# A change to a kernel

A Trainium2 kernel in raw Bass. Each change is traced through the code before it is run; then its result is given, and at the end why.

## The inputs

From the reference program:

~~~python
D_MODEL = 1024
BATCH = 1
SEQ = 512
DEPTH = 2
CHUNK = 64
Q_BLOCK = 128
N_HEADS = 8
QK_NOPE_DIM = 128
QK_ROPE_DIM = 64
V_HEAD_DIM = 128
Q_LORA_RANK = 512
KV_LORA_RANK = 256
ROPE_THETA = 10000.0
MAX_POS_OFFSET = 16384
CONV_WIDTH = 3
D_FF = ((8 * D_MODEL // 3 + 255) // 256) * 256
RMS_EPS = 1e-6
N_MLA_LAYERS = (DEPTH + 1) // 2
N_CONV_LAYERS = DEPTH // 2
MLA_IN_DIM = Q_LORA_RANK + KV_LORA_RANK + QK_ROPE_DIM
kernel_name = "hybrid_mla_shortconv_swiglu_trunk"
_drawn_inputs = setup_inputs
def setup_inputs(seed: int = 0) -> dict:
    key = jax.random.key(seed)
    ks = jax.random.split(key, 24)
    def w(k, shape, fan_in):
        return jax.random.normal(k, shape, jnp.float32) * (fan_in ** -0.5)
    def gain(k, shape):
        return 1.0 + 0.05 * jax.random.normal(k, shape, jnp.float32)
    x = jax.random.normal(ks[0], (BATCH, SEQ, D_MODEL), jnp.float32)
    offset = jax.random.randint(ks[1], (BATCH, 1), 0, MAX_POS_OFFSET, dtype=jnp.int32)
    positions = (offset + jnp.arange(SEQ, dtype=jnp.int32)[None, :]).astype(jnp.int32)
    L_a, L_b = N_MLA_LAYERS, N_CONV_LAYERS
    return {
        "x": x,
        "positions": positions,
        "mla_norm": gain(ks[2], (L_a, D_MODEL)),
        "mla_w_in": w(ks[3], (L_a, D_MODEL, MLA_IN_DIM), D_MODEL),
        "mla_g_cq": gain(ks[4], (L_a, Q_LORA_RANK)),
        "mla_g_ckv": gain(ks[5], (L_a, KV_LORA_RANK)),
        "mla_w_uq": w(ks[6], (L_a, Q_LORA_RANK, N_HEADS * (QK_NOPE_DIM + QK_ROPE_DIM)), Q_LORA_RANK),
        "mla_w_ukv": w(ks[7], (L_a, KV_LORA_RANK, N_HEADS * (QK_NOPE_DIM + V_HEAD_DIM)), KV_LORA_RANK),
        "mla_w_o": w(ks[8], (L_a, N_HEADS * V_HEAD_DIM, D_MODEL), N_HEADS * V_HEAD_DIM),
        "conv_norm": gain(ks[9], (L_b, D_MODEL)),
        "conv_w_in": w(ks[10], (L_b, D_MODEL, 3 * D_MODEL), D_MODEL),
        "conv_w": w(ks[11], (L_b, CONV_WIDTH, D_MODEL), CONV_WIDTH),
        "conv_w_out": w(ks[12], (L_b, D_MODEL, D_MODEL), D_MODEL),
        "ffn_norm": gain(ks[13], (DEPTH, D_MODEL)),
        "ffn_w_gate": w(ks[14], (DEPTH, D_MODEL, D_FF), D_MODEL),
        "ffn_w_up": w(ks[15], (DEPTH, D_MODEL, D_FF), D_MODEL),
        "ffn_w_down": w(ks[16], (DEPTH, D_FF, D_MODEL), D_FF),
        "final_norm": gain(ks[17], (D_MODEL,)),
    }
def setup_inputs(seed=0):
    import zlib
    import numpy as np
    out = dict(_drawn_inputs(seed))
    spreads = {}
    factors = {'mla_norm': 3.256,
     'mla_g_cq': 5.611,
     'mla_g_ckv': 3.639,
     'ffn_norm': 3.196,
     'conv_norm': 4.398}
    for name, (base, spread) in spreads.items():
        noise = np.random.default_rng([zlib.crc32(name.encode()), seed]).standard_normal(out[name].shape)
        drawn = base * np.exp(spread * noise) if base else spread * noise
        out[name] = __import__('jax').numpy.asarray(drawn.astype(out[name].dtype))
    for name, factor in factors.items():
        out[name] = (out[name] * factor).astype(out[name].dtype)
    return out
~~~

## The kernel

This version passes the check below. Parts that the changes do not touch are left out, as marked.

~~~python
from collections import Counter
from contextlib import ExitStack, contextmanager
import math
import numpy as np
import concourse.bass as bass
from concourse import mybir
F32 = mybir.dt.float32
F32R = mybir.dt.float32r
I32 = mybir.dt.int32
ALU = mybir.AluOpType
ACT = mybir.ActivationFunctionType
AX_X = mybir.AxisListType.X
ds = bass.ds
P = 128
SEQ = 512
TOK = SEQ // P
D = 1024
KD = D // P
HEADS, NOPE, ROPE, VDIM = 8, 128, 64, 128
QRANK, KVRANK = 512, 256
KQ, KKV = QRANK // P, KVRANK // P
D_FF = (8 * D // 3 + 255) // 256 * 256
KF = D_FF // P
CONV = 3
EPS = 1e-6
SCALE = 1.0 / math.sqrt(NOPE + ROPE)
HALF = ROPE // 2
SLOT = KD * 2 * P
PAIRS = HEADS // 2
DOWN_K = [range(0, 8), range(8, 16), range(16, KF)]
UQ_N = KQ * 2 * (NOPE + ROPE)
UKV_N = KKV * 2 * (NOPE + VDIM)
KR_N = KD * 2 * ROPE
DOWN_N = [len(ks) * 2 * P for ks in DOWN_K]
DOWN_AHEAD = (DOWN_N * 3)[2:8]
VEC_ROWS = [("mla_norm", KD), ("mla_g_cq", KQ), ("mla_g_ckv", KKV), ("ffn_norm0", KD), ("conv_norm", KD),
            ("ffn_norm1", KD), ("final_norm", KD), ("conv_w", CONV * KD)]
VEC = {}
for _name, _rows in VEC_ROWS:
    VEC[_name] = sum(r for _, r in VEC_ROWS[:len(VEC)])
N_VEC = sum(r for _, r in VEC_ROWS)
FREQ, SIGN, HALF_PI, HEAD_MASK = N_VEC, N_VEC + 1, N_VEC + 2, N_VEC + 3
N_COLS = N_VEC + 5
PT_STEP = 3 * P
QN, QR = 0, 2 * SEQ
KN = QR + SEQ
VV = KN + 2 * SEQ
PT = [VV + TOK * 2 * VDIM, VV + TOK * 2 * VDIM + TOK * PT_STEP + P]
MASK_Q = PT[1] + TOK * PT_STEP + P
MASK_K = MASK_Q + P
MID_TILES = (MASK_K + P) // SEQ
CKV = (HEADS - KKV) * SEQ
PLAIN_ROUNDS = 3
K_PAIRS = KD // 2
HT = SEQ // 2
BLOCK = K_PAIRS * P
X_B11, X_B21, X_B22, X_T1, X_T2, X_T3, X_T4, X_FORMS = range(8)
X_PAIR = X_FORMS * HT
TILE_BYTES = SEQ * 4
SUMS_AT = [0, 6 * TILE_BYTES]
FORMS_AT = 12 * TILE_BYTES
INNER_AT = 40 * TILE_BYTES
INNER_HI_AT = 0
FFN_IN_AT = INNER_AT + 2 * PLAIN_ROUNDS * TILE_BYTES
MIXER_IN_AT = KF * TILE_BYTES
CONV_AT = HEAD_OUT_AT = (0, KD * TILE_BYTES)
SIN_AT, SQ_AT = 16 * TILE_BYTES, 17 * TILE_BYTES
MID_AT = [(38 + i * MID_TILES) * TILE_BYTES for i in range(2)]
ARENA = (38 + 2 * MID_TILES) * TILE_BYTES
PI_BELOW = 3.1415925
ROUND = 1.5 * 2.0 ** 23
FIRST_PIECES = ((0, 0, 256), (0, 256, 512), (0, 512, 1024), (0, 1024, 2048), (1, 0, KR_N))
X_PIECES = ((0, 1), (1, 2), (2, 4), (4, 6), (6, KD))
WARM_UP = 13
MASKED = -float(2.0 ** 93)
Q_BANKS, K_BANKS, V_BANKS, TURNED, HEAD_BANKS = (4, 5, 6), (1, 2), (4, 5), ((7, 0, 7, 0), (7, 0, 6, 0)), (3, 7)
LATENT_BANKS, KEY_BANK, CQ_BANKS = (4, 5), 6, (1, 2, 0, 3)
W_O_BANKS, DOWN_BANKS, CONV_OUT_BANKS = ((4, 5), (2, 6)), ((0, 1), (2, 3)), ((0, 1), (2, 3))
ROUND_USES = dict(b0=6, b1=3, b2=3, b3=3, b4=2, b5=2, b6=2, b7=4)
PROB = [[h * 1280 + x for x in (0, 128, 384, 768)] for h in range(2)]
def two_pi_parts():
    rest, parts = 2 * math.pi, []
    for _ in range(2):
        exponent = math.floor(math.log2(rest))
        unit = 2.0 ** (exponent - 11)
        parts.append(math.floor(rest / unit) * unit)
        rest -= parts[-1]
    return parts + [rest]
class Tally:
    def __init__(self):
        self.base, self.here, self.per, self.i = Counter(), Counter(), {}, None
    def add(self, name, k=1):
        self.here[name] += k
        return self.now(name)
    def now(self, name):
        n = self.base[name] + self.here[name]
        per = self.per.get(name, 0)
        return n if self.i is None or not per else self.i * per + n
    @contextmanager
    def loop(self, engine, rounds, **per):
        self.base, self.here = self.base + self.here, Counter()
        with engine.Fori(0, rounds) as i:
            self.per, self.i = per, i
            yield i
            assert dict(+self.here) == per, (dict(self.here), per)
        self.base += Counter({k: v * rounds for k, v in per.items()})
        self.here, self.per, self.i = Counter(), {}, None
def wait(engine, semaphore, count):
    if not (isinstance(count, int) and count == 0):
        engine.wait_ge(semaphore, count)
def turned_view(t, h, qi):
    c0 = PT[h] + qi * P
    return t[:, c0:c0 + TOK * PT_STEP].rearrange("p (j c) -> p j c", j=TOK)[:, 0:qi + 1, 0:P]
def build(nc, x, head_in, positions, weights_in, out):
    with ExitStack() as ctx:
        def sb(name, cols, dt=F32):
            return ctx.enter_context(nc.sbuf_tensor(name, [P, cols], dt))
        def sem(name):
            return ctx.enter_context(nc.semaphore(name))
        head = sb("head", -(-(N_COLS + KD * SEQ) // 16) * 16)
        vec, xT = head[:, 0:N_COLS], head[:, N_COLS:N_COLS + KD * SEQ]
        arena_at = nc.sbuf_base
        sb("arena", ARENA // 4)
        assert arena_at % 64 == 0 and nc.sbuf_base == arena_at + ARENA
        def placed(name, at, cols, dt=F32R):
            return nc.alloc_sbuf_tensor_at(name, [P, cols], dt, offset=arena_at + at)
        a_hi, a_lo = (placed(n, MIXER_IN_AT + i * KD * TILE_BYTES, KD * SEQ) for i, n in enumerate(("a_hi", "a_lo")))
        f_hi, f_lo = (placed(n, FFN_IN_AT + i * KD * TILE_BYTES, KD * SEQ) for i, n in enumerate(("f_hi", "f_lo")))
        mid_hi, mid_lo = (placed(n, at, MID_TILES * SEQ) for n, at in zip(("mid_hi", "mid_lo"), MID_AT))
        oo_hi, oo_lo = (placed(n, at, HEADS * SEQ) for n, at in zip(("oo_hi", "oo_lo"), HEAD_OUT_AT))
        u_hi, u_lo = (placed(n, at, KD * SEQ) for n, at in zip(("u_hi", "u_lo"), CONV_AT))
        inner, inner_lo = placed("inner", INNER_AT, KF * SEQ, F32), placed("inner_lo", INNER_AT, KF * SEQ)
        inner_hi = placed("inner_hi", INNER_HI_AT, KF * SEQ)
        x_hi, x_lo = (placed(n, FORMS_AT + i * K_PAIRS * X_PAIR * 4, K_PAIRS * X_PAIR) for i, n in enumerate(("x_hi", "x_lo")))
        s_hi, s_lo = ([placed(f"{n}{s}", SUMS_AT[s] + i * 3 * BLOCK * 4, 3 * BLOCK) for s in range(2)]
                      for i, n in enumerate(("s_hi", "s_lo")))
        x_form = [placed(f"x_form{i}", SUMS_AT[i], X_PAIR + HT, F32) for i in range(2)]
        sin, sq = placed("sin", SIN_AT, SEQ, F32), placed("sq", SQ_AT, SEQ, F32)
        raw = [sb(f"raw{s}", SLOT) for s in range(2)]
        w_hi = [sb(f"w_hi{s}", SLOT, F32R) for s in range(2)]
        w_lo = [sb(f"w_lo{s}", SLOT, F32R) for s in range(2)]
        work = sb("work", 6 * SEQ)
        cos = sb("cos", SEQ)
        rstd = sb("rstd", SEQ)
        acc = sb("acc", SEQ)
        ident, ones = sb("ident", P), sb("ones", P)
        row_max, exp_bias, row_sum, row_inv = (sb(n, 8) for n in ("row_max", "exp_bias", "row_sum", "row_inv"))
        numbers = sb("numbers", 9 * TOK + 2)
        (token_rms, token_sum, x_scale, x_scale2, latent_sum, latent_rms, latent_scale, query_sum, query_scale) = (
            numbers[:, k * TOK:(k + 1) * TOK] for k in range(9))
        eps, act_scratch = numbers[:, 9 * TOK:9 * TOK + 1], numbers[:, 9 * TOK + 1:9 * TOK + 2]
        bank = [ctx.enter_context(nc.psum_tensor(f"bank{b}", [P, SEQ], F32)) for b in range(8)]
        A, MID, HEAD_OUT = (a_hi, a_lo), (mid_hi, mid_lo), (oo_hi, oo_lo)
        FFN_IN, CONV_IN, INNER, X = (f_hi, f_lo), (u_hi, u_lo), (inner_hi, inner_lo), (x_hi, x_lo)
        LATENT = tuple(t[:, CKV:CKV + KKV * SEQ] for t in HEAD_OUT)
        def tile(t, m, n=SEQ):
            return t[:, m * SEQ:m * SEQ + n]
        x_tokens = [work[:, j % 3 * D:(j % 3 + 1) * D] for j in range(TOK)]
        query_squares = [acc[:, :], sq[:, :], work[:, 3 * SEQ:4 * SEQ], work[:, 4 * SEQ:5 * SEQ]]
        def piece(t, i):
            s, c0, c1 = FIRST_PIECES[i]
            return t[s][:, c0:c1]
        def final_x(m):
            return raw[m // TOK][:, m % TOK * SEQ:(m % TOK + 1) * SEQ]
        def y_half(j, half):
            return xT[:, j * D + half * SEQ:j * D + (half + 1) * SEQ]
        sums = work[:, 0:3 * BLOCK]
        copies = [[t[:, g * HT:(g + 1) * HT] for t in (work[:, 5 * SEQ:6 * SEQ], acc, cos)] for g in range(2)]
        def gate_half(m, half):
            return work[:, (3 + m) * SEQ + half * HT:(3 + m) * SEQ + (half + 1) * HT]
        def gain(name, m):
            return vec[:, ds(m + VEC[name], 1)] if not isinstance(m, int) else vec[:, VEC[name] + m:VEC[name] + m + 1]
        SWAPPED = ((slice(0, ROPE), slice(ROPE, P)), (slice(ROPE, P), slice(0, ROPE)))
        def tap(t, m):
            return vec[:, VEC["conv_w"] + t * KD + m:VEC["conv_w"] + t * KD + m + 1]
        def turned_bank(h, qi):
            return bank[TURNED[h][qi]][:, 0:(qi + 1) * P].rearrange("p (j c) -> p j c", c=P)
        x_loaded = [sem(f"x_loaded{i}") for i in range(len(X_PIECES))]
        positions_loaded = sem("positions_loaded")
        operands_half_read = sem("operands_half_read")
        raw_loaded = [sem(f"raw_loaded{s}") for s in range(2)]
        piece_loaded = [sem(f"piece_loaded{i}") for i in range(len(FIRST_PIECES))]
        piece_hi = sem("piece_hi")
        piece_split = [sem(f"piece_split{i}") for i in range(len(FIRST_PIECES))]
        tokens_loaded = [sem(f"tokens_loaded{j}") for j in range(TOK)]
        tokens_squared = sem("tokens_squared")
        latent_squared, latent_added = sem("latent_squared"), sem("latent_added")
        hi_split = [sem(f"hi_split{s}") for s in range(2)]
        w_split = [sem(f"w_split{s}") for s in range(2)]
        piece_split[3], piece_split[4] = w_split
        chunk_done = [sem(f"chunk_done{s}") for s in range(2)]
        drained = [sem(f"drained{b}") for b in range(8)]
# ... lines 193 to 235 left out
        def _(sp):
            T = Tally()
            def load_x(i):
                cols = slice(N_COLS + X_PIECES[i][0] * SEQ if i else 0, N_COLS + X_PIECES[i][1] * SEQ)
                sp.dma_start(head[:, cols], head_in[:, cols]).then_inc(x_loaded[i], 16)
            def load(s, c, n=SLOT):
                wait(sp, w_split[s], T.add(f"slot{s}") - 1)
                sp.dma_start(raw[s][:, 0:n].rearrange("p (o n) -> p o n", o=1),
                             weights_in[ds(c, 1), :, 0:n].rearrange("o p n -> p o n")).then_inc(raw_loaded[s], 16)
            def loads(c0, rounds, sizes):
                per = len(sizes)
                with T.loop(sp, rounds, slot0=per // 2, slot1=per // 2) as i:
                    for k, n in enumerate(sizes):
                        load(k % 2, i * per + (c0 + k), n)
                return c0 + rounds * per
            def load_piece(i):
                sl, c0, c1 = FIRST_PIECES[i]
                sp.dma_start(piece(raw, i), weights_in[sl, :, c0:c1]).then_inc(piece_loaded[i], 16)
# ... lines 254 to 266 left out
            for j in range(TOK):
                if j == 3:
                    sp.wait_ge(tokens_squared, 1)
                sp.dma_start(x_tokens[j], x[j * P:(j + 1) * P, :]).then_inc(tokens_loaded[j], 16)
            for c, n in [(3, SLOT), (4, UQ_N), (5, UKV_N)]:
                load(c % 2, c, n)
            c = loads(6, PAIRS - 1, [UQ_N, UKV_N])
            c = loads(c, 2, [SLOT] * 2)
            for layer in range(2):
                c = loads(c, KF // 2, [SLOT] * 2)
                c = loads(c, 2, DOWN_N * 2)
                if layer == 0:
                    c = loads(c, 8, [SLOT] * 2)
            for j in range(TOK - 1):
                sp.wait_ge(left_ready, j + 1)
# ... lines 282 to 288 left out
        def _(pool):
# ... lines 290 to 292 left out
            def do(instruction):
                instruction.then_inc(own, 1)
                n[0] += 1
                pool.wait_ge(own, n[0])
# ... lines 297 to 299 left out
            def add_query_squares(m):
                pool.wait_ge(squared, m + 1)
                if m > 1:
                    pool.wait_ge(query_squares_added, m - 1)
                pool.tensor_tensor(acc[:, :], acc[:, :], query_squares[m], ALU.add).then_inc(query_squares_added, 1)
# ... lines 305 to 313 left out
            for m in range(2, KQ):
                add_query_squares(m)
            def split(s, n=SLOT):
                pool.wait_ge(hi_split[s], T.add(f"slot{s}") - 1)
                pool.tensor_tensor(w_lo[s][:, 0:n], raw[s][:, 0:n], w_hi[s][:, 0:n], ALU.subtract).then_inc(w_split[s], 1)
            T = Tally()
            T.add("slot0", 3)
# ... lines 321 to 329 left out
        def _(pe):
            T = Tally()
            def open_bank(b):
                wait(pe, drained[b], T.add(f"b{b}") - 1)
            def taken(b):
                pe.wait_ge(drained[b], T.now(f"b{b}"))
            def product(o, lhs, rhs, start, stop):
                pe.matmul(o, lhs[0], rhs[0], start=start, stop=False, skip_group_check=True)
                pe.matmul(o, lhs[0], rhs[1], start=False, stop=False, skip_group_check=True)
                return pe.matmul(o, lhs[1], rhs[0], start=False, stop=stop, skip_group_check=True)
            def slot(s, c0):
                return w_hi[s][:, c0:c0 + P], w_lo[s][:, c0:c0 + P]
            def operand(buf, k):
                return tile(buf[0], k), tile(buf[1], k)
            def chunk(s, banks, buf, ks=range(KD), first=True, last=True, ready=None, n0=0):
                pe.wait_ge(w_split[s], T.add(f"slot{s}"))
                if first:
                    for b in banks:
                        open_bank(b)
                k_tiles(s, banks, buf, ks, first, last, ready, n0).then_inc(chunk_done[s], 1)
            def k_tiles(s, banks, buf, ks, first, last, ready=None, n0=0):
                for n, k in enumerate(ks):
                    if ready is not None:
                        pe.wait_ge(operand_ready, ready + k + 1)
                    for m, b in enumerate(banks):
                        mm = product(bank[b][:, :], slot(s, ((n0 + n) * len(banks) + m) * P), operand(buf, k),
                                     first and n == 0, last and n == len(ks) - 1)
                return mm
            def stat(b, tiles):
                if tiles:
                    pe.wait_ge(squares_added, T.add("added", tiles))
                open_bank(b)
                pe.matmul(bank[b][:, :], ones[:, :], acc[:, :], start=True, stop=True).then_inc(stat_summed, 1)
            def token_stat(b, squares):
                open_bank(b)
                for j in range(TOK):
                    mm = pe.matmul(bank[b][:, j:j + 1], squares[:, j * P:(j + 1) * P], ones[:, 0:1], start=True, stop=True)
                mm.then_inc(stat_summed, 1)
            def spread(b, diagonals):
                open_bank(b)
                for j in range(TOK):
                    pe.wait_ge(token_scales, T.add("scales"))
                    mm = pe.matmul(bank[b][:, j * P:(j + 1) * P], ones[:, :], diagonals[:, j * P:(j + 1) * P], start=True, stop=True)
                mm.then_inc(rms_spread, 1)
# ... lines 374 to 378 left out
            for b in LATENT_BANKS:
                open_bank(b)
            for i, (k0, k1) in enumerate(((0, 1), (1, 2), (2, 4), (4, KD))):
                pe.wait_ge(piece_split[i], 1)
                mm = k_tiles(0, LATENT_BANKS, A, range(k0, k1), k0 == 0, k1 == KD, 0, n0=k0)
# ... lines 384 to 403 left out
            def key(s, h):
                b = K_BANKS[h]
                open_bank(b)
                for k in range(KKV):
                    mm = product(bank[b][:, :], slot(s, (k * 4 + h) * P), operand(LATENT, k), k == 0, k == KKV - 1)
                if h == 1:
                    mm.then_inc(keys_done, 1)
                return mm
# ... lines 412 to 424 left out
            def values(s):
                for j in range(TOK):
                    b = V_BANKS[j // 2]
                    if j % 2 == 0:
                        open_bank(b)
                    for k in range(KKV):
                        c = tuple(t[:, k * SEQ + j * P:k * SEQ + (j + 1) * P] for t in LATENT)
                        wv = tuple(t[:, (k * 4 + 2) * P:(k * 4 + 4) * P] for t in (w_hi[s], w_lo[s]))
                        mm = product(bank[b][:, j % 2 * 2 * VDIM:(j % 2 + 1) * 2 * VDIM], c, wv, k == 0, k == KKV - 1)
                mm.then_inc(chunk_done[s], 1)
            def scores():
# ... lines 436 to 438 left out
                for h in range(2):
                    pe.wait_ge(drained[Q_BANKS[h]], queries[h])
                    pe.wait_ge(drained[K_BANKS[h]], keys[h])
                    for qi in range(TOK):
                        L = (qi + 1) * P
# ... lines 444 to 452 left out
            def turn(h, tiles):
                for qi in tiles:
                    pe.wait_ge(probs_ready, T.add("probs"))
                    b = TURNED[h][qi]
                    open_bank(b)
                    for j in range(qi + 1):
                        p0 = PROB[h][qi] + j * P
                        tr = pe.transpose(bank[b][:, j * P:(j + 1) * P], work[:, p0:p0 + P], ident[:, :])
                    tr.then_inc(probs_turned, 1)
                return [(TURNED[h][qi], T.now(f"b{TURNED[h][qi]}")) for qi in tiles]
            def heads(turned, values_taken):
                for b, n in values_taken:
                    pe.wait_ge(drained[b], n)
                for h, o in enumerate(HEAD_BANKS):
                    for b, n in turned[h]:
                        pe.wait_ge(drained[b], n)
                    open_bank(o)
                    for j in range(TOK):
                        v0, p0, n = VV + (j * 2 + h) * VDIM, PT[h] + j * SEQ, SEQ - j * P
                        mm = product(bank[o][:, j * P:], tuple(t[:, v0:v0 + VDIM] for t in MID),
                                     tuple(t[:, p0:p0 + n] for t in MID), j == 0, j == TOK - 1)
                    mm.then_inc(head_done, 1)
# ... lines 475 to 507 left out
            def output(s, m, ks):
                b = W_O_BANKS[s][m]
                if ks[0] == 0:
                    open_bank(b)
                for k in ks:
                    mm = product(bank[b][:, :], slot(s, (k * 2 + m) * P), operand(HEAD_OUT, k), k == 0, k == HEADS - 1)
                return mm
# ... lines 515 to 537 left out
            def winograd(s, b0):
                p, q, r, t = b0, b0 + 1, b0 + 2, b0 + 3
                def block_product(b, weights, block, form, start):
                    for k in range(K_PAIRS):
                        c, n = block * BLOCK + k * P, k * X_PAIR + form * HT
                        mm = product(bank[b][:, 0:HT], tuple(w[:, c:c + P] for w in weights),
                                     tuple(x[:, n:n + HT] for x in X), start and k == 0, k == K_PAIRS - 1)
                    return mm
                blocks, block_sums = (w_hi[s], w_lo[s]), (s_hi[s], s_lo[s])
                pe.wait_ge(w_split[s], T.add(f"slot{s}"))
                for b in range(b0, b0 + 4):
# ... lines 549 to 560 left out
            def ffn(made):
                for f in range(PLAIN_ROUNDS):
                    chunk(0, [0, 1], FFN_IN, ready=None if f else made)
                    if f == 0:
# ... lines 565 to 567 left out
                pe.wait_ge(x_split, T.add("x", K_PAIRS))
                with T.loop(pe, KF // 2 - PLAIN_ROUNDS, slot0=1, slot1=1, sums0=1, sums1=1, copied=6,
                            b0=1, b1=1, b2=1, b3=1, b4=1, b5=1, b6=1, b7=1):
                    winograd(0, 0)
                    winograd(1, 4)
                with T.loop(pe, 2, slot0=3, slot1=3, b0=1, b1=1, b2=1, b3=1):
                    for c in range(6):
# ... lines 575 to 577 left out
                        else:
                            pe.wait_ge(w_split[c % 2], T.add(f"slot{c % 2}"))
                            for m, b in enumerate(banks):
                                for n, k in enumerate(ks):
                                    if c < 3 and m == 0:
                                        pe.wait_ge(operand_ready, made + k + 1)
                                    mm = product(bank[b][:, :], slot(c % 2, (n * 2 + m) * P), operand(INNER, k), False, k == KF - 1)
                                mm.then_inc((tile_summed, chunk_done[c % 2])[m], 1)
                return made + KF
            made = ffn(made)
            for c in range(12):
# ... lines 589 to 614 left out
        def _(act):
            T = Tally()
            def split(s, n=SLOT):
                k = T.add(f"slot{s}")
                act.wait_ge(raw_loaded[s], (k - 1) * 16)
                act.wait_ge(chunk_done[s], k - 1)
                act.activation(w_hi[s][:, 0:n], raw[s][:, 0:n], ACT.Copy).then_inc(hi_split[s], 1)
            def rms(b, width):
                act.wait_ge(stat_summed, T.add("stat"))
                act.activation(bank[b][:, :], bank[b][:, :], ACT.Sqrt, bias=eps[:, 0:1], scale=1.0 / width).then_inc(rms_done, 1)
            def token_rms_of(b, width):
                act.wait_ge(stat_summed, T.add("stat"))
                act.activation(token_rms[:, :], bank[b][:, 0:TOK], ACT.Sqrt, bias=eps[:, 0:1], scale=1.0 / width).then_inc(drained[b], 1)
            def take(dst, src, scale=1.0):
                act.activation(dst, src, ACT.Copy, scale=scale).then_inc(hi_taken, 1)
            def square(src, dst, ring):
                if ring:
                    wait(act, squares_added, max(0, T.add("added") - ring))
                act.activation(dst, src, ACT.Square).then_inc(squared, 1)
            def banks_used(uses):
                for b, n in uses.items():
                    T.add(b, n)
            def square_drained(b, src, dst, ring):
                act.wait_ge(drained[b], T.add(f"b{b}"))
                square(src, dst, ring)
            def take_x(ms):
                for m in ms:
                    for i, (m0, _) in enumerate(X_PIECES):
                        if m == m0:
                            act.wait_ge(x_loaded[i], 16)
                    take(tile(a_hi, m), tile(xT, m), gain("mla_norm", m))
            def first_split(i):
                act.wait_ge(piece_loaded[i], 16)
                act.activation(piece(w_hi, i), piece(raw, i), ACT.Copy).then_inc(piece_hi, 1)
            def idle_sqrt():
                act.activation(act_scratch[:, :], eps[:, :], ACT.Sqrt)
# ... lines 651 to 684 left out
            idle_sqrt()
            for t, b in enumerate(LATENT_BANKS):
                act.wait_ge(drained[b], T.add(f"b{b}"))
                take(tile(LATENT[0], t), tile(work, KQ + t))
# ... lines 689 to 691 left out
            def query_latents(ms):
                for m in ms:
                    take(tile(a_hi, m), bank[CQ_BANKS[m]][:, :], gain("mla_g_cq", m))
# ... lines 695 to 709 left out
            def keys():
                act.wait_ge(keys_done, T.add("keys"))
                for h, b in enumerate(K_BANKS):
                    take(tile(mid_hi[:, KN:], h), bank[b][:, :])
            def queries(s):
                for h in range(2):
                    if h == 0:
                        act.wait_ge(first_query_done, T.add("query"))
                    else:
                        act.wait_ge(chunk_done[s], T.now(f"slot{s}"))
                    take(tile(mid_hi[:, QN:], h), bank[Q_BANKS[h]][:, :])
            def values(s):
                act.wait_ge(chunk_done[s], T.now(f"slot{s}"))
                for h, b in enumerate(V_BANKS):
                    take(tile(mid_hi[:, VV:], h), bank[b][:, :])
            def exps(h):
                for qi in range(TOK):
                    act.wait_ge(max_ready, T.add("max"))
                    k, L = h * TOK + qi, (qi + 1) * P
                    act.activation(work[:, PROB[h][qi]:PROB[h][qi] + L], bank[qi][:, 0:L], ACT.Exp, bias=exp_bias[:, k:k + 1],
                                   scale=query_scale[:, qi:qi + 1], accum_out=row_sum[:, k:k + 1]).then_inc(drained[qi], 1)
            def normalised(h):
                for qi in range(TOK):
                    act.wait_ge(inverse_ready, T.add("inverse"))
                    k, pr = h * TOK + qi, work[:, PROB[h][qi]:PROB[h][qi] + (qi + 1) * P]
                    act.activation(pr, pr, ACT.Copy, scale=row_inv[:, k:k + 1]).then_inc(probs_ready, 1)
            def turned(h, tiles):
                for qi in tiles:
                    act.wait_ge(probs_turned, T.add("turned"))
                    take(turned_view(mid_hi, h, qi), turned_bank(h, qi))
            def rotary_queries():
                act.wait_ge(rotated, T.add("rotated"))
                for h in range(2):
                    take(tile(MID[h][:, QR:], 0), tile(work, 5))
# ... lines 744 to 775 left out
            def residuals(banks, per, sizes, last=False):
                chunks = KD // 2 * per
                for c in range(chunks):
                    pair = c // per
                    if not last or c < chunks - 2:
                        split(c % 2, sizes[c % len(sizes)])
                    if c % per == per - 1:
                        for h, b in enumerate(banks[pair % len(banks)]):
                            square_drained(b, tile(xT, 2 * pair + h), tile(work, 4 + h), 2)
            def silu(m, b):
                act.wait_ge(drained[b], T.add(f"b{b}"))
                act.activation(tile(work, 3 + m), tile(work, 3 + m), ACT.Silu).then_inc(silu_done, 1)
            def x_hi_of(k):
                act.wait_ge(x_formed, T.add("x"))
                act.activation(x_hi[:, k * X_PAIR:(k + 1) * X_PAIR], x_form[k % 2][:, 0:X_PAIR], ACT.Copy).then_inc(x_hi_made, 1)
            def blocks_hi(s):
                k = T.add(f"slot{s}")
                act.wait_ge(formed[s], T.add(f"formed{s}"))
                act.wait_ge(chunk_done[s], k - 1)
                act.activation(w_hi[s][:, :], raw[s][:, :], ACT.Copy).then_inc(hi_split[s], 1)
            def sums_hi_of(s):
                act.activation(s_hi[s][:, :], sums, ACT.Copy).then_inc(sums_hi[s], 1)
            def copy(g, n):
                b = 4 * g + (n == 5)
                act.wait_ge(product_done[n], T.add(f"p{n}"))
                act.activation(copies[g][(1, 5, 6).index(n)], bank[b][:, 0:HT], ACT.Copy).then_inc(product_copied, 1)
            def copy_last(g):
                act.wait_ge(drained[4 * g + 2], T.add(f"b{4 * g + 2}"))
                act.wait_ge(chunk_done[g], T.now(f"slot{g}"))
                act.activation(copies[g][0], bank[4 * g][:, 0:HT], ACT.Copy).then_inc(drained[4 * g], 1)
                T.add(f"b{4 * g}")
            def inner_his(ms, ready):
                for m in ms:
                    if m >= 2 * PLAIN_ROUNDS:
                        act.wait_ge(inner_ready, ready + m + 1)
                    take(tile(inner_hi, m), tile(inner, m))
            def gate():
                blocks_hi(1)
                copy(0, 1)
                sums_hi_of(1)
                copy(0, 5)
                copy(0, 6)
                copy_last(0)
            def ffn(layer):
                idle_sqrt()
                rms(4, D)
                for f in range(PLAIN_ROUNDS):
                    if f < PLAIN_ROUNDS - 1:
                        split(0)
                    act.wait_ge(drained[1], T.add("b1"))
                    for m in range(2):
                        act.activation(tile(work, 3 + m), tile(work, 3 + m), ACT.Silu).then_inc(silu_done, 1)
                    if f < PLAIN_ROUNDS - 1:
                        x_hi_of(2 * f)
                        split(1)
                        x_hi_of(2 * f + 1)
                    else:
                        blocks_hi(0)
                        sums_hi_of(0)
                banks_used(dict(b0=PLAIN_ROUNDS, b2=PLAIN_ROUNDS, b3=PLAIN_ROUNDS, b4=1))
                rest = KF // 2 - PLAIN_ROUNDS
                with T.loop(act, rest - 1, slot0=1, slot1=1, formed0=1, formed1=1, p1=2, p5=2, p6=2, b0=1, b1=1, b2=1, b3=1, b4=1, b6=1):
                    gate()
# ... lines 839 to 851 left out
                silu(1, 3)
                ready = layer * (KF - 2 * PLAIN_ROUNDS) - 2 * PLAIN_ROUNDS
                inner_his(range(2), ready)
                copy(1, 6)
# ... lines 856 to 858 left out
                split(1)
                inner_his(range(12, KF), ready)
                banks_used({f"b{b}": rest for b in (5, 7)})
                residuals(DOWN_BANKS, 3, DOWN_AHEAD, layer == 1)
            residuals(W_O_BANKS, 1, [SLOT])
            ffn(0)
            for c in range(12):
# ... lines 866 to 873 left out
            banks_used(dict(b0=4, b1=4, b2=4, b3=4, b6=1))
            residuals(CONV_OUT_BANKS, 1, [SLOT])
            ffn(1)
            token_rms_of(3, D)
# ... lines 878 to 882 left out
        def _(v):
            T = Tally()
            def do(instruction):
                instruction.then_inc(step, 1)
                T.add("step")
            def settle():
                v.wait_ge(step, T.now("step"))
            def drain(b, instruction):
                instruction.then_inc(drained[b], 1)
                T.add(f"b{b}")
            def ready(instruction):
                instruction.then_inc(operand_ready, 1)
                T.add("operand")
            def all_ready():
                v.wait_ge(operand_ready, T.now("operand"))
            def landed(*banks):
                for b in banks:
                    v.wait_ge(drained[b], T.now(f"b{b}"))
            def done(s):
                v.wait_ge(chunk_done[s], T.now(f"slot{s}"))
            def split(s, n=SLOT):
                v.wait_ge(hi_split[s], T.add(f"slot{s}") - 1)
                v.tensor_tensor(w_lo[s][:, 0:n], raw[s][:, 0:n], w_hi[s][:, 0:n], ALU.subtract).then_inc(w_split[s], 1)
            def at(t, m):
                return t[:, ds(m * SEQ, SEQ)]
            def normed(name, ms):
                hi, rest = A if name == "conv_norm" else FFN_IN
                for m in ms:
                    do(v.tensor_scalar(at(hi, m), at(xT, m), gain(name, m), None, ALU.mult))
                settle()
                for m in ms:
                    ready(v.scalar_tensor_tensor(at(rest, m), at(xT, m), gain(name, m), at(hi, m).bitcast(F32),
                                                 ALU.mult, ALU.subtract))
            def clear_acc():
                wait(v, squares_added, T.now("added"))
                do(v.memset(acc[:, :], 0.0))
                settle()
            def add_squares(buffers):
                for buf in buffers:
                    wait(v, squares_added, T.now("added"))
                    v.wait_ge(squared, T.add("squared"))
                    T.add("added")
                    v.tensor_tensor(acc[:, :], acc[:, :], buf, ALU.add).then_inc(squares_added, 1)
            def inverse_rms(b):
                v.wait_ge(rms_done, T.add("rms"))
                drain(b, v.reciprocal(rstd[:, :], bank[b][:, :]))
                landed(b)
            def scaled(m, b):
                drain(b, v.tensor_tensor(tile(work, m), bank[b][:, :], rstd[:, :], ALU.mult))
            def taken():
                v.wait_ge(hi_taken, T.add("taken"))
            def lo(dst, src, hi):
                return v.tensor_tensor(dst, src, hi, ALU.subtract)
            def rotate(dst, tmp, src, b=None):
                do(v.tensor_tensor(dst, src, cos[:, :], ALU.mult))
                for to, of in SWAPPED:
                    part = v.tensor_tensor(tmp[to, :], src[of, :], sin[of, :], ALU.mult)
                    if to.start and b is not None:
                        drain(b, part)
                        landed(b)
                    else:
                        do(part)
                settle()
                v.tensor_tensor(dst, dst, tmp, ALU.add).then_inc(rotated, 1)
                T.add("rotated")
            def diagonals(dst, scale):
                for j in range(TOK):
                    v.tensor_scalar(dst[:, j * P:(j + 1) * P], ident[:, :], scale[:, j:j + 1], None, ALU.mult).then_inc(token_scales, 1)
            def small(instruction):
                do(instruction)
                settle()
# ... lines 954 to 960 left out
            def first_split(i):
                v.wait_ge(piece_hi, i + 1)
                v.tensor_tensor(piece(w_lo, i), piece(raw, i), piece(w_hi, i), ALU.subtract).then_inc(piece_split[i], 1)
            def x_rest(ms):
                for m in ms:
                    taken()
                    ready(v.scalar_tensor_tensor(tile(a_lo, m), tile(xT, m), gain("mla_norm", m), tile(a_hi, m).bitcast(F32),
                                                 ALU.mult, ALU.subtract))
# ... lines 969 to 980 left out
            def less_turns(unit):
                do(v.tensor_scalar(turns, angle, 1.0 / (2 * math.pi * unit), ROUND, ALU.mult, ALU.add))
                settle()
                do(v.tensor_scalar(turns, turns, ROUND, None, ALU.subtract))
                settle()
                for part in two_pi_parts():
                    do(v.scalar_tensor_tensor(angle, turns, -part * unit, angle, ALU.mult, ALU.add))
                    settle()
# ... lines 989 to 1011 left out
            v.wait_ge(drained[7], T.add("b7"))
            for t, b in enumerate(LATENT_BANKS):
                drain(b, v.scalar_tensor_tensor(tile(work, KQ + t), bank[b][:, :], gain("mla_g_ckv", t), sq[:, :], ALU.mult, ALU.mult))
            v.wait_ge(drained[0], T.add("b0"))
# ... lines 1016 to 1019 left out
            split(0, UQ_N)
            for m, b in enumerate(CQ_BANKS):
                taken()
                drain(b, v.scalar_tensor_tensor(tile(a_lo, m), bank[b][:, :], gain("mla_g_cq", m), tile(a_hi, m).bitcast(F32),
                                                ALU.mult, ALU.subtract))
            T.add("squared", KQ)
            def keys():
                for h, b in enumerate(K_BANKS):
                    taken()
                    drain(b, lo(tile(mid_lo[:, KN:], h), bank[b][:, :], tile(mid_hi[:, KN:], h)))
            def queries():
                for h in range(2):
                    b = Q_BANKS[h]
                    taken()
                    drain(b, lo(tile(mid_lo[:, QN:], h), bank[b][:, :], tile(mid_hi[:, QN:], h)))
            def rotate_queries():
                v.wait_ge(rotary_done, T.add("rope"))
                rotate(tile(work, 5), sq[:, :], bank[Q_BANKS[2]][:, :], b=Q_BANKS[2])
            def rotary_queries():
                taken()
                taken()
                rest = sq[:, :]
                do(lo(rest, tile(work, 5), tile(mid_hi[:, QR:], 0)))
                settle()
                for h in range(2):
                    for half in (0, ROPE):
                        own_dims, other = (slice(half + g * HALF, half + (g + 1) * HALF) for g in (h, 1 - h))
                        ins = v.tensor_copy(tile(MID[h][:, QR:], 0)[other, :], rest[own_dims, :])
                ins.then_inc(rope_ready, 1)
            def values():
                for h, b in enumerate(V_BANKS):
                    taken()
                    drain(b, lo(tile(mid_lo[:, VV:], h), bank[b][:, :], tile(mid_hi[:, VV:], h)))
            def row_maxima(h):
                for qi in range(TOK):
                    k, L = h * TOK + qi, (qi + 1) * P
                    v.wait_ge(scores_done, T.add("scores"))
                    do(v.tensor_reduce(row_max[:, k:k + 1], bank[qi][:, 0:L], AX_X, ALU.max))
                    settle()
                    v.tensor_scalar(exp_bias[:, k:k + 1], row_max[:, k:k + 1], query_scale[:, qi:qi + 1], -1.0,
                                    ALU.mult, ALU.mult).then_inc(max_ready, 1)
            def inverse_sums(h):
                for qi in range(TOK):
                    k = h * TOK + qi
                    v.wait_ge(drained[qi], T.add(f"b{qi}"))
                    v.reciprocal(row_inv[:, k:k + 1], row_sum[:, k:k + 1]).then_inc(inverse_ready, 1)
            def turned(h, tiles):
                for qi in tiles:
                    taken()
                    drain(TURNED[h][qi], lo(turned_view(mid_lo, h, qi), turned_bank(h, qi), turned_view(mid_hi, h, qi)))
            def heads(o):
                for h, b in enumerate(HEAD_BANKS):
                    v.wait_ge(head_done, T.add("heads"))
                    do(v.tensor_copy(HEAD_OUT[0][:, ds(o + h * SEQ, SEQ)], bank[b][:, :]))
                settle()
                for h, b in enumerate(HEAD_BANKS):
                    hi_t, lo_t = (t[:, ds(o + h * SEQ, SEQ)] for t in HEAD_OUT)
                    drain(b, lo(lo_t, bank[b][:, :], hi_t))
            def key_take():
                taken()
                lo(tile(work, 2), tile(work, 1), tile(a_hi, KQ + KKV)).then_inc(key_rest, 1)
# ... lines 1081 to 1120 left out
            def add_result(b, m):
                drain(b, v.tensor_tensor(at(xT, m), bank[b][:, :], at(xT, m), ALU.add))
            def next_operands(banks, ms, name):
                landed(*banks)
                if name:
                    normed(name, ms)
                add_squares([tile(work, 4), tile(work, 5)])
            def conv_out():
                with T.loop(v, 2, slot0=1, slot1=1, b0=1, b1=1, b2=1, b3=1, step=4, squared=4, added=4, operand=4) as i:
                    for s in range(2):
                        banks, ms = (2 * s, 2 * s + 1), [i * 4 + (2 * s + k) for k in range(2)]
                        done(s)
                        for b, m in zip(banks, ms):
                            add_result(b, m)
                        next_operands(banks, ms, "ffn_norm1")
                        split(s)
            def forms(s):
                blocks = [raw[s][:, k * BLOCK:(k + 1) * BLOCK] for k in range(4)]
                s1, s2, s4 = (sums[:, k * BLOCK:(k + 1) * BLOCK] for k in range(3))
                a21, a11, a12, a22 = blocks
                v.wait_ge(raw_loaded[s], T.now(f"slot{s}") * 16)
                wait(v, sums_split[1 - s], T.now(f"sums{1 - s}"))
                do(v.tensor_tensor(s1, a21, a22, ALU.add))
                settle()
                do(v.tensor_tensor(s2, s1, a11, ALU.subtract))
                do(v.tensor_tensor(a21, a11, a21, ALU.subtract))
                settle()
                v.tensor_tensor(s4, a12, s2, ALU.subtract).then_inc(formed[s], 1)
            def forms_split(s):
                v.wait_ge(hi_split[s], T.add(f"slot{s}") - 1)
                v.tensor_tensor(w_lo[s][:, :], raw[s][:, :], w_hi[s][:, :], ALU.subtract).then_inc(w_split[s], 1)
                v.wait_ge(sums_hi[s], T.add(f"sums{s}"))
                v.tensor_tensor(s_lo[s][:, :], sums, s_hi[s][:, :], ALU.subtract).then_inc(sums_split[s], 1)
            def x_forms(name, k):
                buf = x_form[k % 2]
                def form(n):
                    return buf[:, n * HT:(n + 1) * HT]
# ... lines 1158 to 1172 left out
            def x_forms_split(k):
                v.wait_ge(x_hi_made, T.add("x"))
                cols = slice(k * X_PAIR, (k + 1) * X_PAIR)
                v.tensor_tensor(x_lo[:, cols], x_form[k % 2][:, 0:X_PAIR], x_hi[:, cols], ALU.subtract).then_inc(x_split, 1)
            def plain_round(f, name):
                done(0)
# ... lines 1179 to 1184 left out
                if f > 0:
                    x_forms_split(2 * f - 1)
                if f < PLAIN_ROUNDS - 1:
                    split(0)
                    x_forms(name, 2 * f)
# ... lines 1190 to 1194 left out
                settle()
                if f == PLAIN_ROUNDS - 1:
                    forms_split(0)
                    forms(1)
                done(1)
                for b in range(2):
                    drain(2 + b, v.tensor_tensor(tile(inner, 2 * f + b), bank[2 + b][:, :], tile(work, 3 + b), ALU.mult))
                if f < PLAIN_ROUNDS - 1:
                    x_forms_split(2 * f)
                    split(1)
                    x_forms(name, 2 * f + 1)
            def top_left(g, dst):
                v.wait_ge(product_copied, T.add("copied"))
                v.wait_ge(product_done[2], T.add("p2"))
                drain(4 * g + 2, v.tensor_tensor(dst(0, 0), bank[4 * g + 2][:, 0:HT], copies[g][0], ALU.add))
            def top_right(g, dst):
                v.wait_ge(product_copied, T.add("copied", 2))
                v.wait_ge(product_done[3], T.add("p3"))
                drain(4 * g + 1, v.tensor_tensor(dst(0, 1), bank[4 * g + 1][:, 0:HT], copies[g][2], ALU.add))
            def bottom(g, dst):
                done(g)
                v.wait_ge(drained[4 * g], T.add(f"b{4 * g}"))
                do(v.tensor_tensor(dst(1, 1), copies[g][0], copies[g][1], ALU.add))
                drain(4 * g + 3, v.tensor_tensor(dst(1, 0), bank[4 * g + 3][:, 0:HT], copies[g][0], ALU.add))
            def inner_product(f, m, banks):
                landed(*banks)
                v.wait_ge(silu_done, T.add("silu"))
                t = at(inner, f + m)
                v.tensor_tensor(t, t, tile(work, 3 + m), ALU.mult).then_inc(inner_ready, 1)
                T.add("inner")
            def winograd_round(f, last=False):
                def up_half(m, half):
                    return inner[:, ds(f * SEQ + (m * SEQ + half * HT), HT)]
# ... lines 1228 to 1248 left out
            def inner_operands(f, w):
                for b in range(2):
                    do(v.tensor_copy(at(u_hi, f + b), tile(work, w + b)))
                settle()
                for b in range(2):
                    ready(lo(at(u_lo, f + b), tile(work, w + b), at(u_hi, f + b)))
            def inner_rests(ms):
                for m in ms:
                    taken()
                    ready(lo(tile(inner_lo, m), tile(inner, m), tile(inner_hi, m)))
            def ffn(norm, name):
                for f in range(PLAIN_ROUNDS):
                    plain_round(f, norm)
                with T.loop(v, KF // 2 - PLAIN_ROUNDS - 1, slot0=1, slot1=1, sums0=1, sums1=1, copied=6, p2=2, p3=2, silu=2,
# ... lines 1263 to 1269 left out
                def weigh(ms):
                    for m in ms:
                        v.tensor_scalar(final_x(m), tile(xT, m), gain("final_norm", m), None, ALU.mult).then_inc(weighted, 1)
# ... lines 1273 to 1356 left out
            for j in range(TOK):
                v.wait_ge(tokens_turned, TOK + j + 1)
                v.tensor_scalar(y_half(j, 0), bank[j][:, :], query_scale[:, j:j + 1], None, ALU.mult).then_inc(left_ready, 1)
def columns(w, cols):
    return w.reshape(-1, P, w.shape[1])[:, :, cols].transpose(1, 0, 2).reshape(P, -1)
def block_order(chunk):
    a = chunk.reshape(P, K_PAIRS, 2, 2, P)
    return np.concatenate([a[:, :, k, m].reshape(P, -1) for k, m in ((0, 1), (0, 0), (1, 0), (1, 1))], axis=1)
def weight_stream(w):
    def span(c0, n=2 * P):
        return list(range(c0, c0 + n))
# ... lines 1368 to 1373 left out
    def pair(weight, h, parts):
        return columns(weight, [c for at, n in parts for g in (h, h + 1) for c in span(g * sum(n for _, n in parts) + at, n)])
# ... lines 1376 to 1395 left out
def kernel(**inputs):
# ... lines 1397 to 1406 left out
    constants = np.stack([np.tile(freq, P // HALF), np.repeat([1, -1], P // 2), np.full(P, math.pi / 2),
                          np.tile(np.repeat([1, 0], HALF), 2), np.tile(np.repeat([0, 1], HALF), 2)])
# ... lines 1409 to 1417 left out
    args = {n: nc.dram_tensor(n, a.shape, mybir.dt.from_np(a.dtype), kind="ExternalInput").ap() for n, a in arrays.items()}
    out = nc.dram_tensor("out", (SEQ, D), F32, kind="ExternalOutput").ap()
# ... lines 1420 to 1423 left out
~~~

## The check

Each version is built for the chip and then run in the instruction-level simulator with its race detector on. The run must end, and the outputs must be finite and agree with the reference within bounds. A version can fail by a data race, a semaphore race, a deadlock, NaN or inf, wrong values, a read of memory that it has not written, or a refusal by the build. The simulator fills memory that was never written with NaN and refuses most reads of bytes that still belong to an earlier tile. The race detector takes semaphore waits and drains, with what follows from them, as order. Queue order serves between TensorE's matmuls and transposes, except in the row-tile case below; on another engine it does not order a compute instruction's write after an earlier compute instruction's read, whatever the distance. It also counts as data races, when nothing orders them, two engines on one PSUM bank and 32-partition quadrant, reads included; two matmuls from different row tiles of one tiling mode into one bank and quadrant; and two Pool instructions in which different Q7 cores both read or both write the same 16 partitions, the cores being counted from each operand's start partition. A wait on an engine's compute instruction covers its earlier compute instructions. Most reads of SBUF or PSUM bytes last written under another tensor's name are refused, padding included.

## Change 1, to the kernel above

~~~diff
--- before.py
+++ after.py
@@ -57,16 +57,20 @@
 X_B11, X_B21, X_B22, X_T1, X_T2, X_T3, X_T4, X_FORMS = range(8)
 X_PAIR = X_FORMS * HT
 TILE_BYTES = SEQ * 4
-SUMS_AT = [0, 6 * TILE_BYTES]
-FORMS_AT = 12 * TILE_BYTES
-INNER_AT = 40 * TILE_BYTES
+LINE = 64
+SLOT_OFF = (4, 2)
+SUMS_AT = [16, 6 * TILE_BYTES + 48]
+FORMS_AT = 12 * TILE_BYTES + LINE + 0
+INNER_AT = 40 * TILE_BYTES + 2 * LINE
 INNER_HI_AT = 0
-FFN_IN_AT = INNER_AT + 2 * PLAIN_ROUNDS * TILE_BYTES
-MIXER_IN_AT = KF * TILE_BYTES
-CONV_AT = HEAD_OUT_AT = (0, KD * TILE_BYTES)
+FFN_IN_AT = INNER_AT + 2 * PLAIN_ROUNDS * TILE_BYTES + 0
+MIXER_IN_AT = KF * TILE_BYTES + LINE + 32
+HEAD_OUT_AT = (0, KD * TILE_BYTES)
+CONV_AT = (16, KD * TILE_BYTES + 16)
+NUMBERS_AT = 18 * TILE_BYTES
 SIN_AT, SQ_AT = 16 * TILE_BYTES, 17 * TILE_BYTES
-MID_AT = [(38 + i * MID_TILES) * TILE_BYTES for i in range(2)]
-ARENA = (38 + 2 * MID_TILES) * TILE_BYTES
+MID_AT = [(38 + i * MID_TILES) * TILE_BYTES + 2 * LINE for i in range(2)]
+ARENA = (38 + 2 * MID_TILES) * TILE_BYTES + 2 * LINE
 PI_BELOW = 3.1415925
 ROUND = 1.5 * 2.0 ** 23
 FIRST_PIECES = ((0, 0, 256), (0, 256, 512), (0, 512, 1024), (0, 1024, 2048), (1, 0, KR_N))
@@ -123,7 +127,8 @@
         sb("arena", ARENA // 4)
         assert arena_at % 64 == 0 and nc.sbuf_base == arena_at + ARENA
         def placed(name, at, cols, dt=F32R):
-            return nc.alloc_sbuf_tensor_at(name, [P, cols], dt, offset=arena_at + at)
+            off = at % 32
+            return nc.alloc_sbuf_tensor_at(name, [P, cols + off // 4], dt, offset=arena_at + at - off)[:, off // 4:off // 4 + cols]
         a_hi, a_lo = (placed(n, MIXER_IN_AT + i * KD * TILE_BYTES, KD * SEQ) for i, n in enumerate(("a_hi", "a_lo")))
         f_hi, f_lo = (placed(n, FFN_IN_AT + i * KD * TILE_BYTES, KD * SEQ) for i, n in enumerate(("f_hi", "f_lo")))
         mid_hi, mid_lo = (placed(n, at, MID_TILES * SEQ) for n, at in zip(("mid_hi", "mid_lo"), MID_AT))
@@ -137,14 +142,14 @@
         x_form = [placed(f"x_form{i}", SUMS_AT[i], X_PAIR + HT, F32) for i in range(2)]
         sin, sq = placed("sin", SIN_AT, SEQ, F32), placed("sq", SQ_AT, SEQ, F32)
         raw = [sb(f"raw{s}", SLOT) for s in range(2)]
-        w_hi = [sb(f"w_hi{s}", SLOT, F32R) for s in range(2)]
-        w_lo = [sb(f"w_lo{s}", SLOT, F32R) for s in range(2)]
+        w_hi, w_lo = ([sb(f"{n}{s}", SLOT + LINE // 4, F32R)[:, off:off + SLOT] for s, off in enumerate(SLOT_OFF)] for n in ("w_hi", "w_lo"))
         work = sb("work", 6 * SEQ)
         cos = sb("cos", SEQ)
         rstd = sb("rstd", SEQ)
         acc = sb("acc", SEQ)
         ident, ones = sb("ident", P), sb("ones", P)
-        row_max, exp_bias, row_sum, row_inv = (sb(n, 8) for n in ("row_max", "exp_bias", "row_sum", "row_inv"))
+        row_max, exp_bias, row_sum, row_inv = (placed(n, NUMBERS_AT + 32 * i, 8, F32)
+                                               for i, n in enumerate(("row_max", "exp_bias", "row_sum", "row_inv")))
         numbers = sb("numbers", 9 * TOK + 2)
         (token_rms, token_sum, x_scale, x_scale2, latent_sum, latent_rms, latent_scale, query_sum, query_scale) = (
             numbers[:, k * TOK:(k + 1) * TOK] for k in range(9))
~~~

### Trace

1. The diff, hunk by hunk (T = TILE_BYTES = 2048 bytes; offsets are from arena_at).
- Constants: SUMS_AT = [16, 12336]; FORMS_AT = 12T+64 = 24640; INNER_AT = 40T+128 = 82048; FFN_IN_AT = 46T+128; MIXER_IN_AT = 22T+96 = 45152; CONV_AT = (16, 16400); HEAD_OUT_AT, SIN_AT, SQ_AT, INNER_HI_AT unchanged; NUMBERS_AT = 18T = 36864; MID_AT and ARENA grow by 128.
- `placed`: allocates at `at - at % 32` with `off // 4` leading pad columns and returns a slice.
- `w_hi`, `w_lo`: 16 extra columns each, views shifted by 4 elements (slot 0) and 2 elements (slot 1).
- `row_max, exp_bias, row_sum, row_inv`: moved from their own tensors into the arena at 36864 + 32·i.
No semaphore, bank or instruction is added or removed.

2. MID_TILES. QR = 1024, KN = 1536, VV = 2560, PT[0] = 3584, PT[1] = 3584+1536+128 = 5248, MASK_Q = 6912, MASK_K = 7040, (7040+128)/512 = 14. So mid_hi = [38T+128, 52T+128), mid_lo = [52T+128, 66T+128), ARENA = 66T+128 = 135296.

3. Space, per partition. Before: head 4160 columns (N_VEC 70, N_COLS 75, 4171 rounded up to 4176) = 16704; arena 135168; raw 16384; w_hi and w_lo 32768; work 12288; cos, rstd, acc 6144; ident and ones 1024; row tensors 128; numbers 152 (160 padded). Sum: 220768. That exceeds the 208 KiB (212992) that the Trainium skill's "SBUF — State Buffer" gives with the descriptor scratch reserved, and the kernel passes, so the scratch is smaller or absent here; the `bass` set-up lines are left out. Growth: arena +128, four slots +256, row tensors −128, net +256 bytes, total 221024 against 229376 active. The moving of the row tensors suggests a tight budget, but the exact limit cannot be formed from the printed lines.

4. Alignment. Every offset passed to `alloc_sbuf_tensor_at` is a multiple of 32 since arena_at % 64 == 0. The views start at 16 or 8 bytes past that, multiples of 4. The same skill page requires only element-size alignment for operands. For float32r matmul operands beyond that, the Trainium skill does not say. The tokens `[:, :]`, `[:, c0:c1]`, `ds`, `.bitcast` and `.rearrange` now act on APs; `LATENT` and `mid_hi[:, KN:]` already sliced views, and dim 0 still steps one row.

5. FFN phase: do live neighbours overlap? s_hi[0] = [16, 6160), s_lo[0] = [6160, 12304) with pad from 6144 (6160 % 32 = 16), s_hi[1] = [12336, 18480) with pad from 12320, s_lo[1] = [18480, 24624) with pad from 18464. x_hi = [24640, 24640+28672 = 53312), x_lo = [53312, 81984). inner starts at 82048 and ends at 62T+128; f_hi, f_lo = [46T+128, 62T+128), the same relation to inner as before. x_form[0] = [16, 8208), x_form[1] = [12336, 20528). The data ranges of s_hi, s_lo, x_hi, x_lo and inner are disjoint. The pad of s_lo[0], [6144, 6160), covers the last 16 data bytes of s_hi[0]; no instruction names pad columns, since `s_lo[s][:, :]` is the slice. Those bytes are written as s_hi0 by `sums_hi_of` and read as s_hi0 by `block_product`, so the name rule holds.

6. Down projection. inner_hi = [0, 22T = 45056); inner_lo aliases inner as before. `inner_his(range(2))` overwrites [0, 4096), which is s_hi[0] both before and after. Tile boundaries against the sums shift by at most 64 bytes: tile 6 ([12288, 14336)) now also covers s_lo[0]'s tail, tile 12 ([24576, ...)) s_lo[1]'s tail. Question: could a tile be written while its new neighbour is still read? s_lo[0] is finished before slot 1's products, and tile 6 already covered s_hi[1]. Tile 12 already covered x_hi, read by the same last `winograd(1, 4)` products, and `inner_his(range(12, KF))` comes after `split(1)`, which waits `chunk_done[1]`. Closed. Tiles 2 to 11 are written in lines left out.

7. Conv phase. a_hi = [45152, 61536), a_lo = [61536, 77920); `normed("conv_norm")` writes them while inner_hi (ends 45056) and inner_lo (starts 82048) are read: disjoint. u_hi = [16, 16400), u_lo = [16400, 32784) with pad from 16384; disjoint from A. During conv_out, `normed("ffn_norm1")` writes f at 46T+128 upward, clear of u.

8. Attention phase. a_lo ends at 77920, mid_hi starts at 77824+128 = 77952: a 32-byte gap. oo_hi, oo_lo = [0, 32768), sin = [32768, 34816), sq = [34816, 36864), row tensors = [36864, 36992), below a_hi at 45152. Nothing else live in attention lies in 18T to 22T. `tile(a_hi, KQ + KKV)` is tile 6 of 8, in bounds. f_hi is written over mid during W_O as before, with both shifted by 128.

9. The moved row tensors: who writes first? `row_maxima` writes row_max then exp_bias after `settle()`; `exps` reads exp_bias after `max_ready` and writes row_sum via accum_out; `inverse_sums` writes row_inv after `drained[qi]`; `normalised` reads after `inverse_ready`. Each is written before read, under its own name. Later overwriters: byte 36864 is 12224 into x_hi, i.e. pair k = 1 (7168 to 14336), written by `x_hi_of(1)` on ScalarE. Earlier accesses to order: ScalarE's read of row_inv in the last `normalised`, VectorE's reads. `x_hi_of` waits `x_formed` from VectorE, which lies after `turned` (`taken()` on hi_taken, a later ScalarE instruction than `normalised`), and a wait on an engine's compute instruction covers its earlier compute instructions. VectorE's last reads of row_sum are covered by `inverse_ready`, row_max by `max_ready`, both waited by ScalarE. Ordered. No printed line reads the row tensors after attention; the final scaling uses `query_scale` in `numbers`, which stays put.

10. New boundary overlaps across phases. x_hi now reaches 26T+64 and x_lo 40T+64, below inner tile 0 at 40T+128, written in `plain_round`. Layer 1: x_form[0], [1] and x_hi overwrite u, and x_lo overwrites A, as before; u_lo's extra 16 bytes at 32768 to 32784 fall on sin, dead since attention, and inside x_hi k = 1, written after the conv_out matmuls are drained. x_lo now covers 128 fewer bytes of mid. a_hi's start moves away from inner_hi.

11. Weight slots. All writes and reads (`split`, `blocks_hi`, `first_split`, `forms_split`, `slot`, `values`, `winograd`) go through the shifted views; off + SLOT = 2052 ≤ 2064. Pad columns are never read. raw is unshifted, so the DMAs are unchanged. The deciding lines of winograd, x_forms, scores, query and kernel are left out.

12. Weighing. No data ranges that are live together overlap, and no pad is read. The riskiest new access is `x_hi_of(1)` writing over the row tensors, closed by `act.wait_ge(x_formed, T.add("x"))`. Remaining risks are a build refusal for the 256 bytes of growth or for 8-byte-aligned float32r operands; the printed lines show neither. The forecast is a pass.

Verdict before the run: it passes the check (chance of passing: 77 in 100).

### Result

The version passed the check. It also gave the right result on a Trainium2 chip.

## Why change 1 passed

A near version was refused by the build:

~~~text
AssertionError: SBUF tensor u_hi_57 offset=25040 not aligned to 32
  line 1424, in kernel: build(nc, **args, out=out)
  line 135, in build: u_hi, u_lo = (placed(n, at, KD * SEQ) for n, at in zip(("u_hi", "u_lo"), CONV_AT))
  line 135, in <genexpr>: u_hi, u_lo = (placed(n, at, KD * SEQ) for n, at in zip(("u_hi", "u_lo"), CONV_AT))
  line 130, in placed: return nc.alloc_sbuf_tensor_at(name, [P, cols], dt, offset=arena_at + at)
~~~

From that version to this one:

~~~diff
--- before.py
+++ after.py
@@ -128,5 +128,6 @@
         assert arena_at % 64 == 0 and nc.sbuf_base == arena_at + ARENA
         def placed(name, at, cols, dt=F32R):
-            return nc.alloc_sbuf_tensor_at(name, [P, cols], dt, offset=arena_at + at)
+            off = at % 32
+            return nc.alloc_sbuf_tensor_at(name, [P, cols + off // 4], dt, offset=arena_at + at - off)[:, off // 4:off // 4 + cols]
         a_hi, a_lo = (placed(n, MIXER_IN_AT + i * KD * TILE_BYTES, KD * SEQ) for i, n in enumerate(("a_hi", "a_lo")))
         f_hi, f_lo = (placed(n, FFN_IN_AT + i * KD * TILE_BYTES, KD * SEQ) for i, n in enumerate(("f_hi", "f_lo")))
~~~

The place most open to failure was the allocation of arena tensors whose new offsets are not multiples of 32. The rule comes from the message: an SBUF tensor's own offset must be aligned to 32. The Trainium skill's "SBUF — State Buffer" asks only that an operand start at a multiple of its element size, so a 4-byte view may start 16 bytes into an aligned tensor.

The near version passed `offset=arena_at + at` unchanged. `u_hi` has `CONV_AT[0]` = 16, and the message gives offset=25040 = 782·32 + 16, which fits arena_at = 25024 = 391·64. It is the first tensor refused because those placed before it (`a_hi` at 45152, `f_hi`, `mid_hi`, `oo_hi`) have offsets divisible by 32; in the original kernel every offset was.

This version computes `off = at % 32`, allocates at `arena_at + at - off` with `cols + off // 4` columns and returns `[:, off // 4:off // 4 + cols]`. The data still starts at `at`. The leading pad of `s_lo[0]`, [6144, 6160), overlaps the last 16 data bytes of `s_hi[0]`, and that of `u_lo`, [16384, 16400), the end of `u_hi`; the slices keep instructions off those columns, so reads see their writer's name.

The trace in hindsight. Step 4 decided it: every offset given to `alloc_sbuf_tensor_at` is a multiple of 32. Step 3 opens with "head 4160 columns": the count is 4176, which its 16704 bytes use, and its total leaves out the 25024 − 16704 = 8320 bytes that the message's offset puts below `head`. Step 10 is false in one sentence, "x_lo now covers 128 fewer bytes of mid": the overlap went from 38T–40T (4096) to 77952–81984 (4032), 64 fewer. Steps 3, 6 and 9 rested partly on left-out lines (space limit, `inner_his` tiles 2 to 11, `x_forms`). The build, check and chip run settle space and the 8-byte float32r starts.

To carry over. When a change moves tensors placed with `alloc_sbuf_tensor_at` to new byte offsets, take each offset modulo 32 at the allocation call, separately from the operand's element alignment. Where a leading pad restores alignment, check that no instruction names the pad columns that overlap a live neighbour.
